# A change to a kernel

A Trainium2 kernel in raw Bass. Each change is traced through the code before it is run; then its result is given, and at the end why.

## The inputs

From the reference program:

~~~python
D_MODEL = 1024
BATCH = 1
SEQ = 512
DEPTH = 1
CHUNK = 64
EPS = 1e-6
N_BRANCH = 2
CONV_DIM = D_MODEL
CONV_WIDTH = 3
SSM_EXPAND = 2
D_SSM = SSM_EXPAND * D_MODEL
SSM_HEAD_DIM = 64
SSM_HEADS = D_SSM // SSM_HEAD_DIM
SSM_GROUPS = 8
SSM_STATE = 128
SSM_CONV_WIDTH = 4
SSM_CONV_DIM = D_SSM + 2 * SSM_GROUPS * SSM_STATE
DT_MIN = 1e-3
DT_MAX = 1e-1
D_FF = 4 * D_MODEL
N_MOD = 6
N_HEADS_A = 8
HEAD_DIM_A = 64
N_IDX_HEADS = 16
IDX_DIM = 64
TOPK_MAX = 256
N_HEADS_B = 8
QK_NOPE_DIM = 64
QK_ROPE_DIM = 32
V_DIM_B = 64
Q_LORA = 384
KV_LORA = 256
D_MIX = N_HEADS_A * HEAD_DIM_A + N_HEADS_B * V_DIM_B
D_FF_2 = 2816
ROPE_THETA = 10000.0
Q_BLOCK = 128
PROJ_SIZES = (
    N_HEADS_A * HEAD_DIM_A,
    HEAD_DIM_A,
    HEAD_DIM_A,
    N_IDX_HEADS * IDX_DIM,
    IDX_DIM,
    N_IDX_HEADS,
    Q_LORA,
    KV_LORA,
    QK_ROPE_DIM,
)
D_PROJ = sum(PROJ_SIZES)
_drawn_inputs = setup_inputs
def setup_inputs(seed=0):
    out = dict(first_inputs(seed))
    for name, value in second_inputs(seed + 1).items():
        if name != "x":
            out[name + "_2"] = value
    return out
def setup_inputs(seed=0):
    import zlib
    import numpy as np
    out = dict(_drawn_inputs(seed))
    spreads = {}
    factors = {'ssm_conv_b': 8.0,
     'd_skip': 4.972,
     'g_q_lat_2': 5.78,
     'g_kv_lat_2': 3.131,
     'g_ffn2_2': 3.033}
    for name, (base, spread) in spreads.items():
        noise = np.random.default_rng([zlib.crc32(name.encode()), seed]).standard_normal(out[name].shape)
        drawn = base * np.exp(spread * noise) if base else spread * noise
        out[name] = __import__('jax').numpy.asarray(drawn.astype(out[name].dtype))
    for name, factor in factors.items():
        out[name] = (out[name] * factor).astype(out[name].dtype)
    return out
~~~

## The kernel

This version passes the check below. Parts that the changes do not touch are left out, as marked.

~~~python
from contextlib import ExitStack, contextmanager
import numpy as np
import concourse.bass as bass
from concourse import mybir
F32 = mybir.dt.float32
F32R = mybir.dt.float32r
ALU = mybir.AluOpType
ACT = mybir.ActivationFunctionType
AX_X = mybir.AxisListType.X
P = 128
T = 512
TB = T // P
D = 1024
KB = D // P
# ... lines 15 to 33 left out
NH, HD = 8, 64
# ... lines 35 to 41 left out
TILES_START = KB
TILES_SCAN = TILES_START + 1 + GROUPS * (6 + 8) + 8
TILES_BEFORE_UP = TILES_SCAN + 8 + 16 + 16 + 8
TILES_BEFORE_MIX2 = TILES_SCAN + 8 + 16 + 16 + 8 + 64 + 68
VECS, VROWS = 24, 77
PAD = 12
HALVES = (slice(0, T // 2), slice(T // 2, T))
OPS_BEFORE_OUT = KB + 2 * GROUPS + 2 * KB
# ... lines 50 to 56 stand in the diff
def pool_bank(n):
    return n % 4 if n < POOL_OF_FOUR else n % 2
def score_part(n):
    return n // 6, n % 2, n % 3 + 1
def item(i):
    if i < NLAT:
        h, q = divmod(i, TB)
    else:
        q, h = divmod(i - NLAT, NH)
    return h, q, (q + 1) * P
class Tally:
    def __init__(self, name):
        self.name, self.base, self.per, self.i, self.local = name, 0, 0, None, 0
    def add(self, n=1):
        self.local += n
    def now(self, more=0):
        v = self.base + self.local + more
        return v + self.per * self.i if self.i is not None and self.per else v
# ... lines 75 to 82 left out
def turns(eng, n, tallies, per):
    for name in per:
        tallies[name]
    with eng.Fori(0, n) as i:
        for t in tallies.all.values():
            t.base, t.local, t.i, t.per = t.base + t.local, 0, i, per.get(t.name, 0)
        yield i
    wrong = {t.name: t.local for t in tallies.all.values() if t.local != t.per}
    assert not wrong, f"a turn moves {wrong}"
    for t in tallies.all.values():
        t.base, t.local, t.i, t.per = t.base + t.per * n, 0, None, 0
def r32(ap):
    return ap.bitcast(F32)
def build(nc, a, out):
    ctx = ExitStack()
    with ctx:
# ... lines 99 to 109 left out
        ident = fixed("ident", [P, P])
# ... lines 111 to 132 left out
        X = [ctx.enter_context(nc.psum_tensor(f"X{b}", [P, T], F32)) for b in range(4)]
# ... lines 134 to 136 left out
        split_a = (("ahi", [P, KB, T], F32R), ("alo", [P, KB, T], F32R))
        def after_a(tag, *specs):
            return phase(*((n + tag, s, d) for n, s, d in split_a), *specs)[2:]
        ahi, alo, xin, *araw = phase(*split_a, ("xin", [P, TB, D]), *((f"araw{u}", [P, UNIT]) for u in range(8)),
# ... lines 141 to 166 left out
        (kF, otok, pT, qF, qaF, kaF, kiF, va, wix, score, tab64, tab32, qtok, rtmp, vt, rl, biasM, rtok, sm1, nmx,
         sums, rec, m8) = after_a(
            "_t", ("kF", [QH, NH, T]), ("otok", [P, TB, D]), ("pT", [P, 2, T]), ("qF", [QH, NH, T]),
# ... lines 170 to 174 left out
        (lat, _, lhi, llo) = after_a("_l", ("lat", [P, TB, LATB * P]), ("lat_pad", [P, 4 * P * NH - TB * LATB * P]),
# ... lines 176 to 191 left out
        tile_done = sem("tile_done")
        g_free = [sem(f"g_free{b}") for b in range(4)]
        aux_done = sem("aux_done")
        x_free = [sem(f"x_free{b}") for b in range(4)]
# ... lines 196 to 200 left out
        val_ready, val_hi = sem("val_ready"), sem("val_hi")
        act_ready = sem("act_ready")
# ... lines 203 to 218 left out
        pool_done = sem("pool_done")
        lg_done, sm_ready, p_ready = sem("lg_done"), sem("sm_ready"), sem("p_ready")
        pT_ready, pv_done, o_ready = sem("pT_ready"), sem("pv_done"), sem("o_ready")
# ... lines 222 to 234 left out
        def unit(t, k=KB, n=UC):
            return t[:, 0:k * n].rearrange("p (k n) -> p k n", k=k)
        block = ctx.enter_context(nc.Block())
        @block.sync
        def _(sp):
# ... lines 240 to 264 left out
            sp.dma_start(ident[:], a["ident"]).then_inc(c_landed, 16)
# ... lines 266 to 285 left out
            def bc_load(g):
                if t["seg"].base + t["seg"].local:
# ... lines 288 to 334 left out
            with turns(sp, 2, t, {"n": 2, "ada": 2}) as i:
                for m in range(2):
                    load(w_in[:, :, bass.ds(C_GL + D + (2 * i + m) * UC, UC)])
                sp.wait_ge(tile_done, TILES_SCAN)
# ... lines 339 to 355 left out
            for j in range(4):
                load(w_up[:, :, j * UC:(j + 1) * UC])
                if j == 1:
                    sp.wait_ge(tile_done, TILES_BEFORE_UP)
# ... lines 360 to 389 left out
            sp.wait_ge(tile_done, TILES_BEFORE_MIX2)
# ... lines 391 to 413 left out
        def _(pe):
# ... lines 415 to 428 left out
            def take_x(b):
                used = t[f"x{b}"]
                if used.i is not None or used.now() != 0:
                    pe.wait_ge(x_free[b], used.now())
                used.add()
                return X[b]
            def fm_tile(s, m, rh, rl, k=KB, n=UC, b=None, each=None):
# ... lines 436 to 438 left out
                for j in range(k):
                    if each is not None:
                        pe.wait_ge(act_ready, each.now(j + 1))
# ... lines 442 to 444 left out
                last.then_inc(tile_done, 1)
            def half_tile(s, m, half, wh, wl, rh, rl, each=None, k=KB):
                bank = G[2 * s + m] if half else take_g(2 * s + m)
                f, h = slice(m * P, (m + 1) * P), HALVES[half]
                for j in range(k):
                    if each is not None:
                        pe.wait_ge(act_ready, each.now(j + 1))
# ... lines 452 to 464 left out
            def tok_part(dst, s, b, k, n, rh, rl, width=None, each=None):
                wh, wl = unit(whi[s], k, width or n), unit(wlo[s], k, width or n)
                tk = slice(b * P, (b + 1) * P)
                for j in range(k):
                    if each is not None:
                        pe.wait_ge(act_ready, each.now(j + 1))
# ... lines 471 to 474 left out
            def tok_unit(n=UC, each=None):
                s = next_unit()
                for half in range(2):
# ... lines 478 to 481 left out
                    last.then_inc(tile_done, 1)
# ... lines 483 to 487 left out
            def operand(n):
                t["op"].add(n)
                pe.wait_ge(act_ready, t["op"].now())
            pe.wait_ge(c_landed, 32)
            pe.transpose(take_x(0)[:, 0:KB], vc[:], ident[0:KB, 0:KB]).then_inc(aux_done, 1)
# ... lines 493 to 501 left out
            for k in range(KB):
                turn_features(k, xin).then_inc(tile_done, 1)
# ... lines 504 to 516 left out
            pe.transpose(bank[:, 2 * P:2 * P + VROWS], v3[0:VROWS, :], ident[0:VROWS, 0:VROWS]).then_inc(aux_done, 1)
# ... lines 518 to 538 left out
            for j in range(KB):
                pe.wait_ge(act_ready, t["op"].now(j + 1))
# ... lines 541 to 543 left out
            last.then_inc(tile_done, 1)
            t["op"].add(KB)
            def turn_dt():
                pe.wait_ge(dt_ready, 1)
                bank = take_x(0)
                for c in range(TB):
                    last = pe.transpose(bank[:, c * HEADS:(c + 1) * HEADS], ss[0:HEADS, c * P:(c + 1) * P],
                                        ident[0:HEADS, 0:HEADS])
                last.then_inc(aux_done, 1)
            def scan_turn(gemm, ssd, outp, dt=False):
                if gemm:
                    sx = next_unit()
                    fm_tile(sx, 0, ahi, alo)
# ... lines 557 to 563 left out
                if gemm:
                    fm_tile(sx, 1, ahi, alo)
                if ssd:
                    t["xf"].add(4)
                    pe.wait_ge(xf_ready, t["xf"].now())
                    for half in range(2):
                        bank = take_x(half)
                        for c in range(2):
                            ck = slice((2 * half + c) * P, (2 * half + c + 1) * P)
                            for b in range(2):
                                last = pe.transpose(bank[:, c * GW + b * P:c * GW + (b + 1) * P], xf[:, b, ck], ident[:])
                        last.then_inc(aux_done, 1)
                    bank = take_x(2)
                    for c in range(TB):
                        last = pe.transpose(bank[:, c * P:(c + 1) * P], xf[:, 2, c * P:(c + 1) * P], ident[:])
# ... lines 579 to 584 left out
                if gemm:
                    fm_unit(ahi, alo)
# ... lines 587 to 609 left out
                if gemm:
                    sz = next_unit()
                    fm_tile(sz, 0, ahi, alo)
# ... lines 613 to 620 left out
                if gemm:
                    fm_tile(sz, 1, ahi, alo)
                if ssd:
                    t["yt"].add()
                    pe.wait_ge(ytok_ready, t["yt"].now())
                    for b in range(2):
                        bank = take_x(b)
                        for c in range(TB):
                            last = pe.transpose(bank[:, c * P:(c + 1) * P], ytok[:, c, b * P:(b + 1) * P], ident[:])
# ... lines 630 to 646 left out
            fm_tile(s, 0, ahi, alo)
# ... lines 648 to 651 left out
            fm_tile(s, 1, ahi, alo)
# ... lines 653 to 658 left out
            with turns(pe, 2, t, {**both, "ada": 2}) as i:
                for m in range(2):
                    fm_unit(ahi, alo)
                    ada_columns(16 + 4 * i + 2 * m)
            for first in (24, 32):
                with turns(pe, 2, t, {**both, "ada": 2}) as i:
                    for m in range(2):
                        fm_unit(ahi, alo)
                        ada_columns(first + 4 * i + 2 * m)
            operand(KB)
            with turns(pe, 4, t, both):
                fm_unit(ahi, alo)
# ... lines 671 to 679 left out
            for u in range(2):
                for m in range(2):
                    pe.wait_ge(xa_ready, 2 * u + m + 1)
                    half_tile(pair[u], m, 1, unit(whi[pair[u]]), unit(wlo[pair[u]]), chi, clo).then_inc(tile_done, 1)
                    if u == 0 and m == 0:
                        half_sum(1, 0)
            def slab(ups, k, last=False, src=(ahi, alo), hid=(hhi, hlo)):
# ... lines 687 to 693 left out
            def turn_out(k, blocks, ready):
                pe.wait_ge(xg_ready, ready)
                for b in blocks:
                    bank = take_x(b) if k % 4 == 0 else X[b]
                    last = pe.transpose(bank[:, k % 4 * P:(k % 4 + 1) * P], xg[:, k, b * P:(b + 1) * P], ident[:])
                return last
            def last_pair(n, rh, rl):
                slots = []
                def part(k, half):
                    s, m = slots[k // 2 - 2], k % 2
                    last = half_tile(s, m, half, unit(whi[s], n), unit(wlo[s], n), rh, rl, k=n)
                    last.then_inc(tile_done if half else half_done, 1)
# ... lines 706 to 741 left out
            for half in range(2):
                for u in range(2):
# ... lines 744 to 746 left out
                    for m in range(2):
                        last = half_tile(pair[u], m, half, unit(weights[0]), unit(weights[1]), ahi, alo,
                                         t["op"] if u + m == 0 else None)
                        if half:
                            last.then_inc(tile_done, 1)
                        elif u == 0 and m == 0:
                            half_sum(0, 1)
                t["op"].add(KB)
            fm_unit(ahi, alo)
            ada_columns(40, facc)
            fm_unit(ahi, alo)
# ... lines 758 to 781 left out
            swiglu((ahi, alo), (hhi, hlo), twice=True)
            def pool():
                b = pool_bank(t["pool"].local)
                t["pool"].add()
                return take_x(b)
            def tok_parts(n=UC, after=None, each=None):
                s = next_unit()
                for half in range(2):
                    bank = take_g(half)
                    for c in range(2):
                        b = 2 * half + c
                        last = tok_part(bank[:, c * UC:c * UC + n], s, b, KB, n, ahi, alo, UC, each if b == 0 else None)
                        if c:
                            last.then_inc(tile_done, 1)
                        if after is not None:
                            after(b)
            def latent_parts(first, k, n, after):
                s = next_unit()
                for b in range(TB):
                    bank = take_g(b % 2)
                    tok_part(bank[:, 0:n], s, b, k, n, lhi[:, first:first + k, :], llo[:, first:first + k, :])\
                        .then_inc(tile_done, 1)
                    after(b)
            def turn_latent(first, n):
                pe.wait_ge(lat_done, 1)
                for j in range(first, first + n):
                    bank = pool()
                    for b in range(TB):
                        last = pe.transpose(bank[:, b * P:(b + 1) * P], lat[:, b, j * P:(j + 1) * P], ident[:])
                    last.then_inc(pool_done, 1)
            def turn_keys():
                t["k"].add(2)
                pe.wait_ge(k_ready, t["k"].now())
                for keys in (kk, qtok[:, :, UC:UC + P]):
                    bank = pool()
                    for b in range(TB):
                        last = pe.transpose(bank[:, b * P:(b + 1) * P], keys[:, b, :], ident[:])
                    last.then_inc(pool_done, 1)
                t["fm"].add(2)
            def turn_heads(n, w):
                t["k"].add()
                pe.wait_ge(k_ready, t["k"].now())
                for j in range(n):
                    bank = pool()
                    for b in range(TB):
                        last = pe.transpose(bank[0:w, b * P:(b + 1) * P], qtok[:, b, j * w:(j + 1) * w], ident[:])
                    last.then_inc(pool_done, 1)
                t["fm"].add(n)
            def index_scores(u, part):
                pe.wait_ge(fm_ready, 4 + 2 * u)
                for n in range(4 * part - 4, 4 * part):
# ... lines 833 to 835 left out
                    pe.matmul(pool()[:, 0:w], qaF[rows, 2 * (u % 2) + j, q * P:(q + 1) * P], kiF[rows, 0:w],
                              start=True, stop=True).then_inc(pool_done, 1)
            def logits(i):
# ... lines 839 to 844 left out
                if i < NLAT:
# ... lines 846 to 852 left out
            def turn_p(i):
# ... lines 854 to 856 left out
                for j in range(q + 1):
                    last = pe.transpose(bank[:, j * P:(j + 1) * P], pw[i % 4][:, j * P:(j + 1) * P], ident[:])
                last.then_inc(pool_done, 1)
            def values(i):
# ... lines 861 to 864 left out
                for j in range(q + 1):
                    v = vt[:, j, h * HD:(h + 1) * HD] if i < NLAT else va[:, j, :]
# ... lines 867 to 903 left out
            assert t["pool"].local == POOL_OF_FOUR
            def steps(n):
                for _ in range(n):
                    attend(t["at"].now())
                    t["at"].add()
            def after_qa(b):
                if b == 0:
                    turn_heads(4 if t["at"].now() == 0 else 2, QH if t["at"].now() == 0 else P)
                steps(4)
            tok_parts(after=after_qa)
# ... lines 914 to 920 stand in the diff
                last.then_inc(pool_done, 1)
            def out_tile(k0, m):
                if m % 4 == 0:
                    t["os"].base = next_unit()
# ... lines 925 to 937 stand in the diff
                    out_tile(4, m)
                if i in A_TURN:
                    turn_block(A_TURN[i])
            turn_block(3)
            operand(4)
            for m in range(KB):
                out_tile(0, m)
            swiglu((hhi, hlo), (ahi, alo), last=True)
        @block.scalar
        def _(act):
            t = Tallies()
            slot = [0]
            def split_next(loads=1, aside=None):
# ... lines 951 to 954 left out
                if aside is not None:
                    act.activation(aside[:], raw[s][:], ACT.Copy).then_inc(hi_split, 1)
                    return
                if s or t["tile"].i is not None or t["tile"].now():
                    act.wait_ge(tile_done, t["tile"].now())
                act.activation(whi[s][:], raw[s][:], ACT.Copy).then_inc(hi_split, 1)
            def tile():
                t["tile"].add()
                act.wait_ge(tile_done, t["tile"].now())
# ... lines 964 to 982 left out
            def high(dst, src, bias=None):
                t["val"].add()
                act.wait_ge(val_ready, t["val"].now())
                if bias is None:
                    act.activation(dst, src, ACT.Copy).then_inc(val_hi, 1)
                else:
                    act.activation(dst, src, ACT.Identity, bias=bias).then_inc(val_hi, 1)
# ... lines 990 to 1001 left out
            act.sem_inc(x_free[0], 1)
# ... lines 1003 to 1007 left out
            def copy_x(k):
                tile()
                t["x"].add()
                act.activation(xT[:, k, :], G[k % 4][:], ACT.Copy).then_inc(x_ready, 1)
# ... lines 1012 to 1021 left out
            for k in range(KB):
                act.wait_ge(xn_done, k + 1)
                act.activation(xn[k], G[k % 4][:], ACT.Copy).then_inc(g_free[k % 4], 1)
# ... lines 1025 to 1028 left out
            act.activation(whi[0][:, 0:KB * HEADS], raw[0][:, 0:KB * HEADS], ACT.Copy).then_inc(hi_split, 1)
            split_next()
            act.wait_ge(coef_ready, 1)
            for k in range(KB):
                act.activation(ahi[:, k, :], xn[k], ACT.Identity, scale=coef[:, k:k + 1], bias=modT[:, 0, k:k + 1])\
                    .then_inc(val_hi, 1)
            t["val"].add(KB)
            tile()
            act.activation(ss[0:HEADS, :], G[0][0:HEADS, :], ACT.Copy).then_inc(dt_ready, 1)
            act.wait_ge(dt_ready, 1)
            act.sem_inc(g_free[0], 1)
            def unit(loads=1):
                s = slot[0] ^ 1
                split_next(loads)
                return s
# ... lines 1044 to 1051 left out
            def conv_in(b, m, blk):
# ... lines 1053 to 1056 left out
                act.activation(pre[:, m, 3:3 + T], G[b][:], ACT.Copy).then_inc(pre_ready, 1)
                act.wait_ge(pre_ready, t["pre"].now())
                act.sem_inc(g_free[b], 1)
            def scan_parts(g, conv=None):
                t["aux"].add(2)
                aux()
                act.activation(btok[:], X[2][:].rearrange("p (c n) -> p c n", c=TB), ACT.Copy)\
                    .then_inc(x_free[2], 1)
# ... lines 1065 to 1125 left out
            act.activation(acT[0:HEADS, :], X[2][0:HEADS, :], ACT.Copy).then_inc(acT_ready, 1)
# ... lines 1127 to 1144 left out
            gated(cv[:, 0, :], s, 0, ACT.Copy)
            root(X[2], 2, GW)
            gated(cv[:, 1, :], s, 1, ACT.Copy)
# ... lines 1148 to 1156 left out
            for m in range(2):
                gated(cv[:, m, :], s, m, ACT.Copy, used=True)
# ... lines 1159 to 1174 left out
            with turns(act, 2, t, {**both, "tile": 4, "sg": 2}):
                s = unit()
                for m in range(2):
                    gated(ccs[:, m, :], s, m, ACT.Copy, used=True)
# ... lines 1179 to 1208 left out
            def half_highs(half, first, n):
                for k in range(first, first + n):
                    high(ahi[:, k, HALVES[half]], sq[:, k % 2, HALVES[half]], modT[:, 3, k:k + 1])
# ... lines 1212 to 1239 left out
            def stream(hi, gain, k, twice=False):
                t["x"].add()
                act.wait_ge(x_ready, t["x"].now())
                act.activation(hi[:, k, :], xT[:, k, :], ACT.Identity, scale=gain[:, k:k + 1]).then_inc(val_hi, 1)
# ... lines 1244 to 1250 left out
            def ffn_turn(first=False, last=False):
# ... lines 1252 to 1256 left out
                for u in range(4):
                    unit()
                    t["tile"].add(2)
                    for k in (2 * u, 2 * u + 1):
                        if last:
                            stream(ahi, gf, k, True)
# ... lines 1263 to 1271 left out
            def swiglu(hid, loads_after=1, last=False, twice=False):
# ... lines 1273 to 1281 left out
                def slab(pairs, loads_after=1, last=False, first=False):
# ... lines 1283 to 1297 left out
                    for u in range(2 if last else 4):
                        unit(loads_after if u == 3 else 1)
                        t["tile"].add(2)
                        for k in (2 * u, 2 * u + 1):
                            if last:
                                final(k)
                            elif pairs == 3:
                                stream(ahi, gmixT, k)
# ... lines 1306 to 1337 left out
                def half_out(first):
                    for b in range(first, first + 2):
                        act.activation(xout[:, b, 0:T], X[b][:], ACT.Copy).then_inc(x_free[b], 1)
# ... lines 1341 to 1345 left out
            def fm(dst, w=P):
                b = pooled()
                t["fm"].add()
                act.activation(dst, X[b][0:w, :], ACT.Copy).then_inc(fm_ready, 1)
                act.wait_ge(fm_ready, t["fm"].now())
                act.sem_inc(x_free[b], 1)
            def pooled():
                b = pool_bank(t["pool"].local)
                t["pool"].add()
                act.wait_ge(pool_done, t["pool"].now())
                return b
            def index_relus(part):
                for n in range(4 * part - 4, 4 * part):
                    w = (score_part(n)[2] + 1) * P
                    b = pooled()
                    if t["rl"].local >= 2:
# ... lines 1362 to 1365 left out
                    act.sem_inc(x_free[b], 1)
            def attend(i):
# ... lines 1368 to 1372 left out
                if 2 <= i < NALL + 2:
                    w = item(i - 2)[2]
                    b = pooled()
                    if i >= 4:
                        act.wait_ge(pv_done, i - 3)
                    act.activation(pT[:, i % 2, 0:w], X[b][:, 0:w], ACT.Copy).then_inc(pT_ready, 1)
                    act.wait_ge(pT_ready, i - 1)
                    act.sem_inc(x_free[b], 1)
            def latent_highs(first, n):
                for j in range(first, first + n):
                    b = pooled()
                    act.activation(lhi[:, j, :], X[b][:], ACT.Identity, scale=v3T[:, latg0 + j:latg0 + j + 1])\
                        .then_inc(val_hi, 1)
            unit()
            for u in range(3):
# ... lines 1388 to 1394 left out
                for half in range(2):
                    tile()
                    link(act.activation(lat[:, 2 * half:2 * half + 2, u * UC:u * UC + w],
                                        G[half][:].rearrange("p (b n) -> p b n", b=2)[:, :, 0:w], ACT.Copy))
# ... lines 1399 to 1431 left out
                for i in range(16 * u, 16 * u + 16):
                    attend(i)
                t["tile"].add(2)
            for j in range(2):
                fm(qaF[:, 2 + j, :])
            def block_highs(q):
                b = pooled()
                act.activation(ahi[:, 0:4, q * P:(q + 1) * P], X[b][:].rearrange("p (k n) -> p k n", k=4), ACT.Copy)\
# ... lines 1440 to 1452 stand in the diff
                    block_highs(A_TURN[i])
            block_highs(3)
            for u in range(2):
                unit()
                t["tile"].add(4)
                for k in range(4 * u, 4 * u + 4):
                    stream(hhi, gf2T, k)
            swiglu(ahi, last=True)
# ... lines 1461 to 1476 left out
        def _(dve):
# ... lines 1478 to 1480 left out
            def unit(last=False, aside=None):
                s = slot[0]
                if aside is not None:
                    slot[0] ^= 1
                    t["hi"].add()
                    dve.wait_ge(hi_split, t["hi"].now())
                    tt(aside[1][:], raw[s][:], r32(aside[0][:]), ALU.subtract).then_inc(lo_split, 1)
                elif not last:
                    slot[0] ^= 1
                    t["hi"].add()
                    dve.wait_ge(hi_split, t["hi"].now())
                    tt(wlo[s][:], raw[s][:], r32(whi[s][:]), ALU.subtract).then_inc(lo_split, 1)
                return s ^ 1
            def tile():
                t["tile"].add()
                dve.wait_ge(tile_done, t["tile"].now())
# ... lines 1497 to 1503 left out
            def signal(ins, s, name, free=None):
                t[name].add()
                ins.then_inc(s, 1)
                if free is not None:
                    dve.wait_ge(s, t[name].now())
                    dve.sem_inc(free, 1)
            def low(dst, hi, src, bias=None):
                t["vhi"].add()
                t["op"].add()
                dve.wait_ge(val_hi, t["vhi"].now())
                if bias is None:
                    tt(dst, src, r32(hi), ALU.subtract).then_inc(act_ready, 1)
                else:
                    stt(dst, src, bias, r32(hi), ALU.add, ALU.subtract).then_inc(act_ready, 1)
# ... lines 1518 to 1527 left out
            def invert(b):
                t["rt"].add()
                dve.wait_ge(rt_ready, t["rt"].now())
                dve.sem_inc(x_free[b], 1)
                link(dve.reciprocal(rinv[:], rinv[:]))
                t["aux"].add()
            def norm_split(hi, lo, gain, bias=None):
                add_squares()
                invert(1)
                dve.wait_ge(tile_done, t["tile"].now())
                def value(k):
                    dve.wait_ge(act_ready, t["op"].now())
                    signal(stt(sq[:, k % 2, :], xT[:, k, :], gain[:, k:k + 1], rinv[:], ALU.mult, ALU.mult),
# ... lines 1541 to 1560 left out
            def ada_unit(buf, acc):
                b = t["ada"].local % 2
# ... lines 1563 to 1570 left out
            for k in range(KB):
# ... lines 1572 to 1574 left out
                elif k < KB - 1:
# ... lines 1576 to 1586 left out
            tt(wlo[0][:, 0:n0], raw[0][:, 0:n0], r32(whi[0][:, 0:n0]), ALU.subtract).then_inc(lo_split, 1)
# ... lines 1588 to 1593 left out
            dve.sem_inc(x_free[1], 1)
# ... lines 1595 to 1598 left out
            dve.sem_inc(x_free[3], 1)
# ... lines 1600 to 1602 left out
            def value(k):
                if k >= 2:
                    dve.wait_ge(act_ready, t["op"].now())
                signal(ts(sq[:, k % 2, :], xn[k], coef[:, k:k + 1], modT[:, 0, k:k + 1], ALU.mult, ALU.add),
                       val_ready, "val")
            value(0)
            for k in range(KB):
# ... lines 1610 to 1612 left out
                low(alo[:, k, :], ahi[:, k, :], sq[:, k % 2, :])
# ... lines 1614 to 1623 left out
            dve.sem_inc(x_free[0], 1)
# ... lines 1625 to 1638 left out
            def convs(first, blks):
                steps = []
                for m, blk in zip((first, first + 1), blks):
                    t["pre"].add()
                    seen = t["pre"].local
                    def step(j, m=m, blk=blk, seen=seen):
                        if j == 0:
                            dve.wait_ge(pre_ready, t["pre"].now(seen - t["pre"].local))
# ... lines 1647 to 1661 left out
            def decay_parts(q):
                for half in range(2):
                    aux()
                    tt(by_head(xdt[:, 2 * half:2 * half + 2, :]), two(X[half]),
                       group_heads(DT, 2 * half, 2 * half + 2, q), ALU.mult).then_inc(x_free[half], 1)
# ... lines 1667 to 1670 left out
                dve.sem_inc(x_free[3], 1)
# ... lines 1672 to 1681 left out
            def state_parts(q, between):
# ... lines 1683 to 1685 left out
                for c in (1, 2):
# ... lines 1687 to 1692 left out
                    if c == 1:
                        link(ins)
                        dve.sem_inc(x_free[2], 1)
                    else:
                        signal(ins, st_ready, "st", x_free[3])
# ... lines 1698 to 1700 left out
                dve.sem_inc(x_free[2], 1)
                link(tt(by_head(ytok[:, 3:4, :]), X[3][:, 0:GW].rearrange("p (c r d) -> p c r d", c=1, r=RH),
                        group_heads(EAC, 3, 4, q), ALU.mult))
                dve.sem_inc(x_free[3], 1)
                dve.tensor_copy(ytok[:, 0, :], X[0][:, 0:GW])
                tt(ytok[:, 1, :], ytok[:, 1, :], X[0][:, GW:2 * GW], ALU.add).then_inc(x_free[0], 1)
                signal(tt(ytok[:, 2:4, :], ytok[:, 2:4, :], X[1][:].rearrange("p (c n) -> p c n", c=2), ALU.add),
                       ytok_ready, "yt", x_free[1])
                for b in range(2):
# ... lines 1710 to 1712 left out
                    dve.sem_inc(x_free[b], 1)
                    tt(yf[:, b, :], yf[:, b, :], zs[:, b, :], ALU.mult).then_inc(yf_ready, 1)
            def scan_turn(g, gemm, ssd, outp, s=None):
                q = g - 1
                steps = []
                if outp:
                    t["sq"].add(2)
                    dve.wait_ge(sq_ready, t["sq"].now())
                    signal(tt(ss[:], sq[:, 0, :], sq[:, 1, :], ALU.add), ss_added, "ss")
# ... lines 1722 to 1727 left out
                if outp:
                    invert(2)
                    for b in range(2):
                        signal(stt(sq[:, b, :], yf[:, b, :], v3T[:, bass.ds(normw0 + 2 * (g - 2) + b, 1)], rinv[:],
# ... lines 1732 to 1752 left out
                elif ssd:
# ... lines 1754 to 1759 left out
                elif gemm:
# ... lines 1761 to 1767 left out
            tt(heads(TOEND), X[1][:, 0:P].rearrange("p (c h) -> p c h", c=TB), heads(AC), ALU.subtract)\
# ... lines 1769 to 1771 left out
            for b in range(3):
                dve.sem_inc(x_free[b], 1)
            scan_turn(1, True, True, False)
            with turns(dve, GROUPS - 2, t, {"hi": 4, "tile": 14, "aux": 10, "sq": 2, "ss": 1, "rt": 1, "val": 2,
                                            "vhi": 2, "op": 2, "pre": 4, "exp": 4, "st": 1, "yt": 1, "step": 18}) as i:
# ... lines 1777 to 1782 left out
            def group_sums():
                t["sq"].add(2)
                dve.wait_ge(sq_ready, t["sq"].now())
                signal(tt(ss[:], sq[:, 0, :], sq[:, 1, :], ALU.add), ss_added, "ss")
            def group_values(g):
                invert(2)
                for b in range(2):
                    signal(stt(sq[:, b, :], yf[:, b, :], v3T[:, normw0 + 2 * g + b:normw0 + 2 * g + b + 1], rinv[:],
# ... lines 1791 to 1794 left out
            def conv_products(s):
                for m in range(2):
                    tile()
                    signal(tt(pre[:, m, 3:3 + T], G[2 * s + m][:], cv[:, m, :], ALU.mult), sg_used, "used", g_free[2 * s + m])
# ... lines 1799 to 1894 left out
            def residual(s, m, k, gain):
# ... lines 1896 to 1898 left out
                signal(stt(dst, src, gain, dst, ALU.mult, ALU.add), x_ready, "x", g_free[2 * s + m])
# ... lines 1900 to 1907 left out
            def second_half(k):
                h, s, m = HALVES[1], pair[k // 2 - 2], k % 2
                tile()
                signal(stt(xT[:, k, h], G[2 * s + m][:, h], modT[:, 2, k:k + 1], xT[:, k, h], ALU.mult, ALU.add), x_ready, "x",
# ... lines 1912 to 1919 left out
            def half_invert(b, half):
                t["rt"].add()
                dve.wait_ge(rt_ready, t["rt"].now())
                dve.sem_inc(x_free[b], 1)
                link(dve.reciprocal(rinv[:, HALVES[half]], rinv[:, HALVES[half]]))
                t["aux"].add()
            def half_value(k, half):
                h = HALVES[half]
                dve.wait_ge(act_ready, t["op"].now())
                signal(stt(sq[:, k % 2, h], xT[:, k, h], coef[:, k:k + 1], rinv[:, h], ALU.mult, ALU.mult), val_ready, "val")
            def half_low(k, half):
                h = HALVES[half]
                low(alo[:, k, h], ahi[:, k, h], sq[:, k % 2, h], modT[:, 3, k:k + 1])
# ... lines 1933 to 1970 left out
            def stream(hi, lo, gain, k, twice=False):
                t["vhi"].add()
                t["op"].add()
                dve.wait_ge(val_hi, t["vhi"].now())
                stt(lo[:, k, :], xT[:, k, :], gain[:, k:k + 1], r32(hi[:, k, :]), ALU.mult, ALU.subtract)\
                    .then_inc(act_ready, 1)
# ... lines 1977 to 1986 left out
            def ffn_turn(first=False, last=False):
                for u in range(4):
# ... lines 1989 to 1991 left out
                    for m in range(2):
                        gate_used(s, m)
                        signal(tt(sq[:, m, :], gs[:, m, :], gs[:, m, :], ALU.mult), val_ready, "val")
# ... lines 1995 to 1997 left out
                if first:
                    dve.wait_ge(ada_used, 24)
                    link(tt(modT[:, 5, :], X[3][:, 40:48], badaT[:, 40:48], ALU.add))
                    dve.sem_inc(x_free[3], 1)
                for u in range(4):
                    s = unit()
                    for m in range(2):
                        residual(s, m, slice(2 * u + m, 2 * u + m + 1), modT[:, 5, 2 * u + m:2 * u + m + 1])
                        if last:
                            stream(ahi, alo, gf, 2 * u + m, True)
            ffn_turn(True)
            with turns(dve, 2, t, {"hi": 8, "tile": 16, "sg": 8, "val": 8, "vhi": 8, "op": 8, "x": 8}):
# ... lines 2010 to 2013 left out
            def swiglu(hid, last=False, twice=False):
                s0 = unit()
                invert(1)
                if twice:
                    aux()
                    link(stt(rr[:], X[0][:], 1.0 / D, rinv[:], ALU.mult, ALU.mult))
                    dve.sem_inc(x_free[0], 1)
# ... lines 2021 to 2030 left out
                def slab(pairs, last=False, first=False):
                    for u in range(pairs):
                        s = unit() if u or not first else s0
                        for m in range(2):
                            tile()
                            signal(tt(gs[:, m, :], G[2 * s + m][:], norms[:], ALU.mult), gr_ready, "gr",
# ... lines 2037 to 2052 left out
                    for u in range(2 if last else 4):
                        s = unit()
                        for m in range(2):
                            residual(s, m, slice(2 * u + m, 2 * u + m + 1), 0.5)
                            if pairs == 3 and not last:
                                stream(ahi, alo, gmixT, 2 * u + m)
# ... lines 2059 to 2064 left out
                def last_pair():
# ... lines 2066 to 2074 left out
                    def second_half(k):
                        tile()
                        signal(part(k, odd), x_ready, "x", g_free[2 * slots[k // 2 - 2] + k % 2])
# ... lines 2078 to 2087 left out
                    dve.sem_inc(x_free[2], 1)
# ... lines 2089 to 2108 left out
            dve.sem_inc(x_free[2], 1)
# ... lines 2110 to 2132 left out
            def key_half(half):
# ... lines 2134 to 2143 left out
                signal(tt(wix[:, b2, :], src[:, :, M_WI:M_WI + IDX_HEADS], rows_of(1, 2 * half, 2, IDX_HEADS), ALU.mult),
                       k_ready, "k", g_free[half])
            def latent_lows(first, n):
                for j in range(first, first + n):
                    b = pool_bank(t["pool"].local)
                    t["pool"].add()
                    t["vhi"].add()
                    dve.wait_ge(val_hi, t["vhi"].now())
                    signal(stt(llo[:, j, :], X[b][:], v3T[:, latg0 + j:latg0 + j + 1], r32(lhi[:, j, :]), ALU.mult,
                               ALU.subtract), act_ready, "op", x_free[b])
# ... lines 2154 to 2239 left out
            def some_rounds(n):
                for _ in range(n):
                    next(rounds, None)
            def blocks_turned(n):
                t["pool"].add(n)
                t["fm"].add(n)
                dve.wait_ge(pool_done, t["pool"].now())
            for u in range(2):
                unit()
                if u:
                    some_rounds(1)
                    blocks_turned(4)
                else:
                    turned(2)
                for b in range(TB):
                    query_block(b)
# ... lines 2256 to 2266 stand in the diff
                dve.wait_ge(p_ready, 4 * g + 4)
                link(dve.reciprocal(rec[:, at:at + 4], sums[:, at:at + 4]))
                dve.wait_ge(pv_done, 4 * g + 4)
                if g < NH:
                    dst = otok[:, :, D // 2 + g * HD:D // 2 + (g + 1) * HD]
                else:
                    dst = otok[:, (g - NH) // 2, g % 2 * UC:(g % 2 + 1) * UC].rearrange("p (h d) -> p h d", h=4)
# ... lines 2274 to 2280 stand in the diff
                    _, q, w = item(i)
                    if i < NLAT:
                        scale, mask = QH ** -0.5, biasM[:, T - w:T]
                    else:
                        scale, mask = HD ** -0.5, score[:, SOFF[q]:SOFF[q] + w] if q else nmask[:]
                    dve.wait_ge(lg_done, i + 1)
                    if i >= 4:
                        dve.wait_ge(pT_ready, i - 3)
# ... lines 2289 to 2292 left out
                if i >= 8 and i % 4 == 0:
                    heads_out(i // 4 - 2)
            for u in range(2):
                unit()
                turned(2 if u else 4)
                for i in range(16 * u, 16 * u + 16):
                    attend(i)
                    if i % 8 == 5:
# ... lines 2301 to 2307 stand in the diff
                b = pool_bank(t["pool"].local)
                t["pool"].add()
                t["vhi"].add()
                dve.wait_ge(val_hi, t["vhi"].now())
                cut = slice(q * P, (q + 1) * P)
                signal(tt(alo[:, 0:4, cut], X[b][:].rearrange("p (k n) -> p k n", k=4), r32(ahi[:, 0:4, cut]),
                          ALU.subtract), act_ready, "op", x_free[b])
            def out_tile(m, final):
                tile()
                ins = stt(xT[:, m, :], G[m % 2][:], 1.0, xT[:, m, :], ALU.mult, ALU.add)
                if final:
                    signal(ins, x_ready, "x", g_free[m % 2])
                else:
                    link(ins)
                    dve.sem_inc(g_free[m % 2], 1)
            for i in range(2 * 16, STEPS):
# ... lines 2324 to 2342 stand in the diff
            block_low(3)
            for u in range(2):
                unit()
                for m in range(4 * u, 4 * u + 4):
                    out_tile(m, True)
                    stream(hhi, hlo, gf2T, m)
            swiglu((ahi, alo), last=True)
INPUTS = ("x", "c", "w_ada", "b_ada", "ln1", "ln2", "w_in", "conv_w", "ssm_conv_w", "ssm_conv_b", "dt_bias",
          "a_log", "d_skip", "ssm_norm_w", "w_conv_out", "w_ssm_out", "w_o", "w_up", "w_down", "final_norm",
          "g_ffn1_2", "w1_gate_2", "w1_up_2", "w1_down_2", "g_mix_2", "w_in_2", "g_q_lat_2", "g_kv_lat_2",
          "w_uq_2", "w_ukv_2", "w_out_2", "g_ffn2_2", "w2_gate_2", "w2_up_2", "w2_down_2", "g_final_2")
def constants():
# ... lines 2355 to 2363 left out
    return {
        "ident": np.eye(P, dtype=np.float32),
# ... lines 2366 to 2383 left out
~~~

## The check

Each version is built for the chip and then run in the instruction-level simulator with its race detector on. The run must end, and the outputs must be finite and agree with the reference within bounds. A version can fail by a data race, a semaphore race, a deadlock, NaN or inf, wrong values, a read of memory that it has not written, or a refusal by the build. The simulator fills memory that was never written with NaN and refuses most reads of bytes that still belong to an earlier tile.

## Change 1, to the kernel above

~~~diff
--- before.py
+++ after.py
@@ -50,7 +50,8 @@
 XREADY_END = 8 + 8 + 32 + 8 + 24 + 8 + 24 + 8
 NLAT, NALL = 32, 64
 STEPS = NALL + 6
-B_TURN, B_FIRST, B_EVERY = 38, 40, 3
+B_TURN, B_FIRST, B_EVERY = {32: 4, 33: 5, 34: 6, 37: 7}, 39, 3
+SPLIT_B, SPLIT_A_HIGH, SPLIT_A_LOW = 35, 50, 52
 A_TURN = {46: 0, 54: 1, 62: 2}
 POOL_OF_FOUR = LATB + 2 + 4 * (2 + 12) + 3 * 4
 SOFF = {1: 0, 2: 256, 3: 640}
@@ -914,7 +915,7 @@
             tok_parts(after=after_qa)
             turn_heads(2, P)
             def turn_block(q):
-                pe.wait_ge(o_ready, 2 + q)
+                pe.wait_ge(o_ready, NH // 2 + 1 + q)
                 bank = pool()
                 for k in range(4):
                     last = pe.transpose(bank[:, k * P:(k + 1) * P], otok[:, q, k * P:(k + 1) * P], ident[:])
@@ -925,13 +926,14 @@
                 fm_tile(t["os"].base, m % 4, ahi[:, k0:k0 + 4, :], alo[:, k0:k0 + 4, :], 4, T, m % 2)
             for i in range(t["at"].now(), STEPS):
                 attend(i)
-                if i == B_TURN:
-                    pe.wait_ge(o_ready, 1)
-                    for k in range(4, KB):
-                        bank = pool()
-                        for b in range(TB):
-                            last = pe.transpose(bank[:, b * P:(b + 1) * P], otok[:, b, k * P:(k + 1) * P], ident[:])
-                        last.then_inc(pool_done, 1)
+                if i in B_TURN:
+                    k = B_TURN[i]
+                    pe.wait_ge(o_ready, k - 3)
+                    bank = pool()
+                    for b in range(TB):
+                        last = pe.transpose(bank[:, b * P:(b + 1) * P], otok[:, b, k * P:(k + 1) * P], ident[:])
+                    last.then_inc(pool_done, 1)
+                if i == B_FIRST:
                     operand(4)
                 m, rest = divmod(i - B_FIRST, B_EVERY)
                 if 0 <= m < KB and rest == 0:
@@ -1440,13 +1442,15 @@
                     .then_inc(val_hi, 1)
             for i in range(2 * 16, STEPS):
                 attend(i)
-                if i == B_TURN:
-                    act.wait_ge(tile_done, t["tile"].now())
-                    for k in range(4, KB):
-                        b = pooled()
-                        act.activation(ahi[:, k, :], X[b][:], ACT.Copy).then_inc(val_hi, 1)
-                m, rest = divmod(i - B_FIRST, B_EVERY)
-                if 0 <= m < KB and rest == 0 and m % 4 == 0:
+                if i in B_TURN:
+                    if i == NLAT:
+                        act.wait_ge(tile_done, t["tile"].now())
+                    b = pooled()
+                    act.activation(ahi[:, B_TURN[i], :], X[b][:], ACT.Copy).then_inc(val_hi, 1)
+                if i == SPLIT_B:
+                    unit()
+                if i == SPLIT_A_HIGH:
+                    t["tile"].add(4)
                     unit()
                     t["tile"].add(4)
                 if i in A_TURN:
@@ -2256,11 +2260,14 @@
                     if u == 0 and b:
                         index_sums(3, b)
                 dve.sem_inc(k_ready, 1)
-                unit()
-                some_rounds(1)
+                if u:
+                    unit()
+                    some_rounds(1)
                 blocks_turned(4)
                 for b in range(TB):
                     key_block(u, b)
+                    if u == 0 and b == 1:
+                        unit()
                 dve.sem_inc(k_ready, 1)
             def heads_out(g):
                 b, at = 2 + g % 2, 4 * (g % 4)
@@ -2274,7 +2281,7 @@
                 link(tt(dst, X[b][:, 0:UC].rearrange("p (m d) -> p m d", m=4),
                         rec[:, at:at + 4].unsqueeze(2).broadcast_to([P, 4, HD]), ALU.mult))
                 dve.sem_inc(x_free[b], 1)
-                if g >= NH - 1 and g % 2:
+                if g % 2:
                     dve.sem_inc(o_ready, 1)
             def attend(i):
                 if i < NALL:
@@ -2301,7 +2308,7 @@
                         rope_half(i // 8 % 2)
                         if i % 16 > 8:
                             dve.sem_inc(k_ready, 1)
-                    elif i % 4:
+                    else:
                         some_rounds(1)
             t["pool"].add(2)
             def block_low(q):
@@ -2324,19 +2331,19 @@
                 if i == NLAT + 24:
                     some_rounds(3 * TOPK // 8 + 1)
                 attend(i)
-                some_rounds(1)
+                if i in (36, 38) or i > 38 and i != SPLIT_A_LOW:
+                    some_rounds(1)
                 m, rest = divmod(i - 1 - B_FIRST, B_EVERY)
                 if 0 <= m < KB and rest == 0:
                     out_tile(m, False)
-                if i == B_TURN:
-                    for k in range(4, KB):
-                        b = pool_bank(t["pool"].local)
-                        t["pool"].add()
-                        t["vhi"].add()
-                        dve.wait_ge(val_hi, t["vhi"].now())
-                        signal(tt(alo[:, k, :], X[b][:], r32(ahi[:, k, :]), ALU.subtract), act_ready, "op", x_free[b])
-                m, rest = divmod(i - B_FIRST, B_EVERY)
-                if 0 <= m < KB and rest == 0 and m % 4 == 0:
+                if i in B_TURN:
+                    k = B_TURN[i]
+                    b = pool_bank(t["pool"].local)
+                    t["pool"].add()
+                    t["vhi"].add()
+                    dve.wait_ge(val_hi, t["vhi"].now())
+                    signal(tt(alo[:, k, :], X[b][:], r32(ahi[:, k, :]), ALU.subtract), act_ready, "op", x_free[b])
+                if i in (SPLIT_B, SPLIT_A_LOW):
                     unit()
                 if i in A_TURN:
                     block_low(A_TURN[i])
~~~

### Trace

1. Hunks in order.
 - Constants: `B_TURN` becomes {32:4, 33:5, 34:6, 37:7}, `B_FIRST` 39, and splits are set at 35, 50, 52.
 - PE `turn_block`: waits `o_ready` at `NH // 2 + 1 + q`, that is 5+q.
 - PE loop: one otok column block per turn step into a pool bank; `operand(4)` moves to step 39.
 - ACT loop: one `ahi[:, k, :]` per turn step, `unit()` at 35 and 50, tile tally moved.
 - DVE key loop: for u=0 one round is dropped and `unit()` goes after `key_block(0, 1)`.
 - `heads_out`: `o_ready` rises for every odd g.
 - DVE query loop: `elif i % 4` becomes `else`.
 - DVE last loop: rounds thinned, one `alo[:, k, :]` per turn step, `unit()` at 35 and 52.

2. Which otok bytes does each B turn need? `item(i)` for i<32 gives h=i//4, so group g is head g. `heads_out(g)` writes columns 512+64g. Block k covers columns 128k, which are heads 2(k-4) and 2(k-4)+1. `heads_out(i // 4 - 2)` runs at i=4g+8: g=1 at 12, 3 at 20, 5 at 28, 7 at 36. `o_ready` is then 1, 2, 3, 4. The waits `k - 3` are 1, 2, 3, 4 for k=4..7. Each wait covers exactly the two heads it needs.

3. A blocks: g=9 at step 44 gives 5, g=11 at 52 gives 6, g=13 at 60 gives 7, g=15 at 68 gives 8. `NH // 2 + 1 + q` is 5, 6, 7, 8. For g>=8 the destination is `otok[:, (g - NH) // 2, ...]`, so g=9 completes block 0 and g=15 block 3. The increment follows `link(tt(dst, ...))`; that the helper waits is not printed, but the following `sem_inc(x_free[b], 1)` and `sem_inc(o_ready, 1)` stand as before. Only DVE increments in the printed lines, and PE's waits ascend 1 to 8, so no count is ambiguous.

4. Can the three engines disagree about pool order? Each performs `attend(i)` first, then the B turn of the same i, then any A turn. PE starts this loop at `t["at"].now()`; ACT and DVE start at 32. `after_qa` adds 16 per unit and is sized for at=0 and a later call, matching ACT's `16 * u` loops, so PE starts at 32 too. ACT has counted the two `fm(qaF...)` banks and DVE has `t["pool"].add(2)`, matching `turn_heads(2, P)`. Total takes stay four. After `POOL_OF_FOUR` the banks alternate X[0], X[1], while `heads_out` uses `2 + g % 2`. These never meet.

5. Could three consecutive turns at 32, 33, 34 lock the two banks? At step 32 PE takes a pool bank for turned p, then one for k=4. The k=4 turn needs ACT's free from the second `fm(qaF...)`, which lies ahead of ACT's last loop. ACT's copy follows its `attend(32)`; DVE's subtract then frees the bank through `x_free[b]`. For its pool banks PE step 33 needs only DVE's free of the k=4 bank and ACT's free in `attend(32)`. The chain runs forward each time. At 37 PE waits for DVE's `heads_out(7)` at 36, which waits `p_ready` 32 and `pv_done` 32. The last group proves that item 63 is finished by PE step 68, so item 31 is finished by PE step 36. There is no cycle.

6. Who still reads `ahi[:, 4]` and `alo[:, 4]` at 32? ACT waits `tile_done` at `t["tile"].now()` when `i == NLAT`, after both `t["tile"].add(2)`. This is the value the old code waited for at 38, since nothing was added between. It covers the last `tok_parts`. DVE writes `alo` only after `val_hi`. ACT's later turns inherit the wait in program order. Reads and writes of the shared bank are ordered too: ACT reads, `val_hi`, DVE reads, free, then PE.

7. Does PE multiply before all four B blocks exist? `operand(4)` sits at `i == B_FIRST`=39, before `out_tile(4, 0)` in the same step, and DVE's fourth `act_ready` comes at 37. The A blocks first increment at 46 on DVE, in queue order behind. They write `ahi[:, 0:4]` while B reads `ahi[:, 4:8]`, so the regions are disjoint.

8. Weight slots. Call the output units B0, B1, A0, A1. B0 was split by the query loop. ACT's `unit()` at 35 puts B1 into the slot of the last query unit, whose tiles were awaited at 32. At 50, `t["tile"].add(4)` accounts for B0's tiles, issued on PE at 39, 42, 45, 48, and `unit()` then waits for them before overwriting B0's slot with A0. The second add(4) accounts for B1 at 51, 54, 57, 60. The old total of eight is kept, so the next `unit()` waits for B1 before A1 overwrites it. DVE writes `wlo` only after `hi_split`, hence after the same waits.

9. Could ACT at 50 wait forever? PE's tile at 48 is m=3 in G[1], needing DVE's release of m=1 at step 43. DVE's `out_tile` runs at 40, 43, 46, 49, up to 61, and the loop reaches 69. PE at 51 calls `next_unit()` for B1, whose low half DVE wrote at 35. All producers are earlier. The SP load lines are left out, but their order is not altered.

10. Moved `unit()` in the key loop: `key_block(0, 0)` and `key_block(0, 1)` consume the unit already split, while the moved call prepares the following one. One call remains in each half of each u, so `hi` and `slot` counts agree with ACT. PE needs the new low part only after the key tiles. Of tiles, ACT's high part waits on earlier ones alone, so its `tile_done` wait is satisfiable.

11. Are enough top-k rounds done before a mask is used? Old count before `attend(40)`: 3 in the key loop, 20 in the query loop (five of every eight), 8 in steps 32..39, total 31. New: 2, then 28 (seven of every eight), then steps 36, 38, 39, total 33. Before step 48 it is 41 against 39. At 56 `some_rounds(3 * TOPK // 8 + 1)` drains the rest; step 52's omission is before that drain and merely enlarges it. The new count is never behind at a mask's first use.

12. Do rounds now outrun their scores? `index_sums(3, b)` belongs to the key loop at u=0. The one removed round stood after it, and the added ones are in the later query loop. The generator's body is left out, so its scratch is not judged; each call is in DVE program order, and consecutive calls already occur in the drain.

13. Weighing: no printed line yields a fault. The riskiest new access is the ACT write of `ahi[:, 4, :]` at step 32, closed by the `tile_done` wait under `i == NLAT`; next is A0's overwrite of B0's slot, closed by `t["tile"].add(4)` ahead of `unit()`. The remaining doubt lies in the unseen rounds and attend bodies. The forecast is a pass.

Verdict before the run: it passes the check (chance of passing: 88 in 100).

### Result

The version passed the check. It also gave the right result on a Trainium2 chip.

## Why change 1 passed

A near version deadlocked:

~~~text
DeadlockException: Deadlock detected!
simulate(): machine quiescent with 6 timeline(s) still parked — deadlock:
  Core 0: ACT waits for PE, PE waits for ACT.
  The program has branches, so an instruction said to be still to come may never run.
  Core 0: ACT is stuck at I-12023 (EventSemaphore, just before kernel.py:1448): tile_done (Sem124) is 345 and must be >= 349. PE I-7511 (Matmult, kernel.py:445) would add 1, but comes 15 instructions after I-7493, where PE is stuck; 83 more instructions would add to it.
[cut]
~~~

From that version to this one:

~~~diff
--- before.py
+++ after.py
@@ -1444,11 +1444,12 @@
                 attend(i)
                 if i in B_TURN:
-                    act.wait_ge(tile_done, t["tile"].now())
+                    if i == NLAT:
+                        act.wait_ge(tile_done, t["tile"].now())
                     b = pooled()
                     act.activation(ahi[:, B_TURN[i], :], X[b][:], ACT.Copy).then_inc(val_hi, 1)
                 if i == SPLIT_B:
                     unit()
+                if i == SPLIT_A_HIGH:
                     t["tile"].add(4)
-                if i == SPLIT_A_HIGH:
                     unit()
                     t["tile"].add(4)
~~~

The tightest place is the ACT branch for `B_TURN`. Turn 37 comes after `SPLIT_B`=35, while B's output tiles are issued by PE only from `B_FIRST`=39, behind `operand(4)`. Any ACT wait at 37 that counts those tiles closes a ring.

The near version had that wait. It ran `t["tile"].add(4)` at `SPLIT_B` and `act.wait_ge(tile_done, t["tile"].now())` at every B turn. The message shows ACT stuck with `tile_done` 345 and needing 349, exactly four more. The wait stands just before line 1448, the copy of a B turn, and 37 is the only B turn after the `add(4)` at 35, so this is turn 37: ACT never makes the k=7 copy and its `val_hi`. DVE then cannot give the fourth `act_ready`, and PE cannot pass `operand(4)` to issue the four tiles. The message confirms ACT and PE wait on each other, though it does not name PE's wait. It says that PE waits for ACT, while `act_ready` is raised by DVE, so PE may be parked at an earlier wait than `operand(4)`; the tiles stay unissued either way.

This version adds the four only at `SPLIT_A_HIGH`=50, where B0's tiles from 39, 42, 45 and 48 are already issued, and makes the B turns' own `tile_done` wait only under `if i == NLAT`. By the code, either edit alone removes the ring; neither alone was run.

At 32 the wait still covers the earlier tiles that read `ahi` and `alo`. The deciding rule comes from the code: at a wait, a tally may include only tiles the partner can issue without the waiter's later work. The message bears it out.

The trace in hindsight. The forecast was right. Steps 6 and 8 decided it: the `i == NLAT` wait uses the old tally, and `add(4)` comes at 50 when B0's tiles are issued. The trace did not spell out the ring at turn 37, but its reasons exclude it.

Step 5 overreaches: "The last group proves that item 63 is finished by PE step 68". `STEPS` is 70, and PE's `turn_block(3)` stands after the loop, so that wait proves only step 69; item 31 then follows by 37. Turn 37 comes after `attend(37)`, so the conclusion survives.

Steps 5, 10 and 12 rested partly on left-out attend, slot and rounds bodies. The pass settles those doubts for the simulator, and the chip gave the right result. Step 11 recounts correctly: 31 against 33, 39 against 41.

To carry over. When a turn is split into steps placed around a weight-slot split, check at each counted wait whether the running tally already includes tiles that the other engine can issue only after this engine's later steps.
